# A change to a kernel

A Trainium2 kernel in raw Bass. Each change is traced through the code before it is run; then its result is given, and at the end why.

## The inputs

From the reference program:

~~~python
D_MODEL = 1024
BATCH = 1
SEQ = 256
DEPTH = 2
GRID_W = 64
CTX_LEN = 256
HEAD_DIM = 64
ATTN_SCALE = HEAD_DIM ** -0.5
BLOCK = 128
N_MIX_HEADS = D_MODEL // HEAD_DIM
A_HEADS = N_MIX_HEADS // 2
A_KV_HEADS = A_HEADS // 4
A_WINDOW = 128
B_HEADS = N_MIX_HEADS - A_HEADS
NA_KH_MAX = 8
NA_KW = 16
NA_QCOLS = 16
NA_KCOLS = 32
C_HEADS = D_MODEL // (2 * HEAD_DIM)
C_VDIM = 2 * HEAD_DIM
ROPE_THETA = 10000.0
ROPE_AXIS_DIM = HEAD_DIM // 2
FF_DIM = 256 * math.ceil(8 * D_MODEL / (3 * 256))
N_EXPERTS = 8
TOP_K = 2
EXPERT_FF = 7 * D_MODEL // 2
LN_EPS = 1e-5
N_EVEN = (DEPTH + 1) // 2
N_ODD = DEPTH // 2
DN_ALPHA = (2 * DEPTH) ** 0.25
DN_BETA = (8 * DEPTH) ** -0.25
MASK_VALUE = -1e30
A_Q = A_HEADS * HEAD_DIM
A_KV = A_KV_HEADS * HEAD_DIM
B_W = B_HEADS * HEAD_DIM
AB_SPLITS = [A_Q, A_Q + A_KV, A_Q + 2 * A_KV, A_Q + 2 * A_KV + B_W, A_Q + 2 * A_KV + 2 * B_W]
AB_IN = A_Q + 2 * A_KV + 3 * B_W
AB_OUT = A_Q + B_W
C_QK = C_HEADS * 2 * HEAD_DIM
~~~

The reference program's inputs, by name, type and shape:

~~~text
x: float32 [1, 256, 1024]
c: float32 [1, 1024]
ctx: float32 [1, 256, 1024]
c_ctx: float32 [1024]
w_mod: float32 [2, 1024, 6144]
b_mod: float32 [2, 6144]
ln_g: float32 [2, 2, 1024]
ln_b: float32 [2, 2, 1024]
w_in_ab: float32 [1, 1024, 2304]
w_out_ab: float32 [1, 1024, 1024]
sink_a: float32 [1, 8]
rpb_b: float32 [1, 8, 15, 31]
w_in_c: float32 [1, 1024, 3072]
w_out_c: float32 [1, 1024, 1024]
lam_c: float32 [1, 4, 64]
subln_c: float32 [1, 128]
w_ffn_up: float32 [1, 1024, 5632]
w_ffn_down: float32 [1, 2816, 1024]
w_router: float32 [1, 1024, 8]
w_exp_up: float32 [1, 8, 1024, 7168]
w_exp_down: float32 [1, 8, 3584, 1024]
~~~

## The kernel

This version passes the check below. Parts that the changes do not touch are left out, as marked.

~~~python
import math
from contextlib import ExitStack
import numpy as np
import concourse.bass as bass
from concourse import mybir
F32 = mybir.dt.float32
F32R = mybir.dt.float32r
U32 = mybir.dt.uint32
I32 = mybir.dt.int32
ALU = mybir.AluOpType
ACT = mybir.ActivationFunctionType
AX = mybir.AxisListType
P = 128
D = 1024
# ... lines 15 to 17 left out
BLK = 4
# ... lines 19 to 38 left out
SCALE = HD ** -0.5
# ... lines 40 to 47 left out
MRING = 8
# ... lines 49 to 53 left out
NS = 3
BIG = 2 * P
SLOTS = BIG + NS * LANE
# ... lines 57 to 95 left out
def item_constants():
# ... lines 97 to 111 left out
    cm[:, M_3N:M_3N + NE] = NS * n[:NE]
    cm[:, M_NI:M_NI + NI] = n
    for j in range(NS):
        cm[:, M_SLOT + j * NI:M_SLOT + (j + 1) * NI] = NS * n + j
    return cm
def trunk(nc, x, ctx_in, vecs, consts, item_consts, w_mod, ln_g, ln_b, w_in_ab, w_out_ab, sink_a, rpb, w_in_c,
          w_out_c, lam_c, subln, w_up, w_down, w_router, w_eup, w_edown, out):
    ctx = ExitStack()
    with ctx:
        base = 16512
        def sb(name, shape, dt, off):
            return nc.alloc_sbuf_tensor_at(name, shape, dt, offset=base + off)
        def sem(name):
            return ctx.enter_context(nc.semaphore(name))
        K = 1024
        X = sb("X", [P, BLK, D], F32, 0)
# ... lines 128 to 137 left out
        VT = sb("VT", [P, 160], F32, o); o += 640
        ST = sb("ST", [P, KT, LANE], F32, o); o += 1024
        MODC = sb("MODC", [P, DEPTH, 48, 2], F32, o); o += 768
        SINK = sb("SINK", [P, A_HEADS], F32, o); o += 32
        LAMP = sb("LAMP", [P, 4 * HD], F32, o); o += 1024
        SUBC = sb("SUBC", [P, 1], F32, o); o += 32
        SM = sb("SM", [P, 384], F32, o); o += 1536
# ... lines 145 to 169 left out
        GATE = sb("GATE", [P, 2, D], F32, R0 + 64 * K)
# ... lines 171 to 174 left out
        NST = EFT // 4
        up_order = [(0, "g", 0), (0, "g", 1), (1, "g", 0), ("big", "g", 0),
                    (1, "g", 1), (2, "g", 0), (2, "g", 1), ("big", "g", 1),
                    (0, "u", 0), (0, "u", 1), (1, "u", 0), ("big", "u", 0),
                    (1, "u", 1), (2, "u", 0), (2, "u", 1), ("big", "u", 1)]
        order = [(who, what, st, kh) for st in range(NST) for who, what, kh in up_order]
        order += [(who, "d", st, 0) for st in range(NST) for who in (0, 1, "big", 2)]
        order += [(who, "d", st, 1) for st in range(NST) for who in (0, "big", 1)]
        order += [(2, "d", st, 1) for st in range(NST)]
        CPI = len(order)
        BPI = 6 * NST
        SPI = CPI - BPI
        big_at = [q for q, o in enumerate(order) if o[0] == "big"]
        small_at = [q for q, o in enumerate(order) if o[0] != "big"]
        assert CPI % MRING == 0 and len(big_at) == BPI
        FS = sb("FS", [P, KT, NS * LANE], F32, 0)
# ... lines 191 to 196 left out
        BH = sb("BH", [P, 2, CW], F32R, 60 * K)
        RAWA = sb("RAWA", [P, 4, CW], F32, 76 * K)
        RAWAL = sb("RAWAL", [P, 4, CW], F32R, 76 * K)
# ... lines 200 to 205 stand in the diff
        GS = sb("GS", [P, NS, EFT, LANE], F32, R0 + 40 * K)
        o = R0 + 40 * K + 4 * NS * EFT * LANE
        MT = sb("MT", [P, 2, 512], F32, o); o += 4096
        AF = sb("AF", [P, 2, 512], F32, o); o += 4096
        TL = sb("TL", [P, 2, 4, BIG], F32R, o - 8192)
        SSIL = sb("SSIL", [P, NS, P], F32, o); o += 4 * NS * P
        assert o <= R0 + 60 * K
        CM = sb("CM", [P, CM_ALL], F32, R0 + 60 * K)
# ... lines 214 to 222 stand in the diff
        MX = lambda g: SM[:, (g % 2) * 8:(g % 2) * 8 + 8]
        MM = lambda g: SM[:, 16 + (g % 2) * 4:20 + (g % 2) * 4]
        NM = lambda g: SM[:, 24 + (g % 2) * 4:28 + (g % 2) * 4]
        SU = lambda g: SM[:, 32 + (g % 2) * 4:36 + (g % 2) * 4]
        SD = lambda g: SM[:, 40 + (g % 2) * 4:44 + (g % 2) * 4]
        SE = lambda g: SM[:, 48 + (g % 2) * 4:52 + (g % 2) * 4]
        RI = lambda g: SM[:, 56 + (g % 2) * 4:60 + (g % 2) * 4]
        LT = SM[:, 64:72]
        LAM = SM[:, 72:73]
        SS = lambda q: SM[:, 256 + 16 * q:264 + 16 * q]
        SR2 = lambda q: SM[:, 264 + 16 * q:272 + 16 * q]
        ST6 = SM[:, 96:144].rearrange("p (b s) -> p b s", b=4)
        MV = SM[:, 144:152].rearrange("p (b s) -> p b s", b=4)
        SV = SM[:, 152:156]
        SQ = SM[:, 156:160]
        RS = SM[:, 160:164]
        NMR = SM[:, 164:168]
        M8 = SM[:, 176:192].rearrange("p (b e) -> p b e", b=2)
        IF = SM[:, 192:208].rearrange("p (b e) -> p b e", b=2)
        DIF, EXD, SUD = SM[:, 208:210], SM[:, 210:212], SM[:, 212:214]
        WTOP = SM[:, 214:218].rearrange("p (b r) -> p b r", b=2)
        OH = SM[:, 288:320].rearrange("p (b r e) -> p b r e", b=2, r=2)
        OHW = SM[:, 320:352].rearrange("p (b r e) -> p b r e", b=2, r=2)
        MASKS = SR[:, 0:16].rearrange("p (b e) -> p b e", b=2)
        MASKP = SR[:, 16:144].rearrange("p (b c) -> p b c", b=2)
        POS = SR[:, 144:288].rearrange("p (b c) -> p b c", b=2)
        KEYC, RANK, PRES0, PRES, NIT, IDXC = (SR[0:NC, 288 + i:289 + i] for i in range(6))
        KEYR, CMPR = SR[0:NC, 296:304], SR[0:NC, 304:312]
# ... lines 251 to 256 stand in the diff
        def mod_row(n):
            if n < MOD_PRE:
                return ROWS_PRE[:, n % 2, :].rearrange("p (j q) -> p j q", j=4)
# ... lines 260 to 271 left out
        for nh in range(2):
# ... lines 273 to 275 left out
        for st in range(FT // 2):
# ... lines 277 to 280 left out
        for nh, u, nk, k0 in units:
# ... lines 282 to 287 left out
        for nh in range(2):
# ... lines 289 to 291 left out
        for nh in range(2):
# ... lines 293 to 424 left out
        s_bused = sem("big_chunk_used")
# ... lines 426 to 437 left out
        s_y = sem("expert_out_copied")
        s_gtp = sem("return_matrix_in_psum")
        s_gtc = sem("return_matrix_ready")
        s_sc2 = sem("scattered_in_psum")
# ... lines 442 to 447 stand in the diff
        s_lame = sem("lambda_exp_done")
        s_dve = sem("vector_chain")
# ... lines 450 to 560 left out
        def expert_raw(q):
            slot = q % MRING
            return RAWA[:, slot, :] if slot < 4 else RAWB[:, slot - 4, :]
        def expert_low(q):
            slot = q % MRING
# ... lines 566 to 580 left out
        def small_used(who, what, st, h, i):
            return s_sused, i * SPI + (SPI + small_at.index(order.index((who, what, st, h))) + 1)
# ... lines 583 to 586 left out
        def _(sp):
# ... lines 588 to 590 left out
            def load_tokens(half):
                cols = slice(half * 512, (half + 1) * 512)
                for b in range(2):
                    sp.dma_start(X[:, b, cols], ctx_in[0, b * P:(b + 1) * P, cols]).then_inc(s_x[half], 16)
                    sp.dma_start(X[:, 2 + b, cols], x[0, b * P:(b + 1) * P, cols]).then_inc(s_x[half], 16)
# ... lines 596 to 637 left out
            for n, (b, half) in enumerate(((2, 0), (2, 1), (3, 0), (3, 1))):
                cols = slice(half * 512, (half + 1) * 512)
                sp.wait_ge(s_fin, n + 1)
                sp.dma_start(out[0, (b - 2) * P:(b - 1) * P, cols], X[:, b, cols]).then_inc(s_out, 16)
# ... lines 642 to 691 left out
        def _(pe):
            mm = nc.tensor.matmul
# ... lines 694 to 700 left out
            def mod_columns(n, bank):
                pe.wait_ge(s_modrow, n + 1)
                for j in range(4):
                    at = (mod_block(n) * 4 + j) * 2
# ... lines 705 to 776 left out
            def h_halves():
                for n, b in enumerate(ln_blocks(0)):
# ... lines 779 to 784 left out
                    for dt in range(KT):
                        bank, at = half_place(1, turn, dt)
# ... lines 787 to 790 left out
            def turn_latents(n):
# ... lines 792 to 796 left out
                for dt in range(KT):
                    bank, at = half_place(2, 0, dt)
# ... lines 799 to 802 left out
            def turn_context(part):
# ... lines 804 to 808 left out
                for dt in range(4 * part, 4 * part + 4):
                    bank, at = half_place(2, 1, dt)
# ... lines 811 to 1124 left out
            def router():
                pe.wait_ge(s_wr, 16)
                for k in (0, 4, 1, 5, 2, 6, 3, 7):
# ... lines 1128 to 1132 left out
                    last = mm(PS[lane:lane + LANE, 4, 0:SEQ], WR[:, k, :], F[:, k, CTX:TOK],
# ... lines 1134 to 1137 left out
                for b in range(2):
                    last = mm(PS[:, 5, b * NE:(b + 1) * NE], LSUM[:, b * P:(b + 1) * P], CM[:, M_SUM:M_SUM + NE],
# ... lines 1140 to 1144 left out
                for b in range(2):
                    mm(PS[0:NC, 3, 8:16], one[:, 0:NC], MASKS[:, b, :], start=(b == 0), stop=(b == 1))
                pe.wait_ge(s_rm, 2)
                for b in range(2):
                    last = mm(PS[0:NC, 3, 0:1], MASKP[:, b, :], one[:, 0:1], start=(b == 0), stop=(b == 1))
                last.then_inc(s_rk, 1)
                mm(PS[:, 2, 0:8], tri, MASKS[:, 0, :], start=True, stop=True)
                mm(PS[:, 2, 8:16], tri, MASKS[:, 1, :], start=True, stop=False)
                mm(PS[:, 2, 8:16], one, MASKS[:, 0, :], start=False, stop=True).then_inc(s_rk, 1)
                pe.wait_ge(s_pr, 1)
                mm(PS[0:NC, 3, 16:24], one[0:NC, 0:NC], CMPR, start=True, stop=True).then_inc(s_nd, 1)
                pe.wait_ge(s_pp, 1)
                mm(PS[0:NC, 3, 24:25], tri[0:NC, 0:NC], PRES, start=True, stop=True).then_inc(s_ix, 1)
                pe.wait_ge(s_isel, 1)
                n = (NS + 1) * NI
                mm(PS[0:1, 3, 32:32 + n], CM[0:NC, M_C:M_C + 1], CHOICE, start=True, stop=True)
                mm(PS[0:1, 3, 72:72 + n], CM[0:NC, M_E:M_E + 1], CHOICE, start=True, stop=True).then_inc(s_tb, 1)
            def gather_small(dt):
                for b in range(2):
                    last = mm(PS[:, 7 if dt < 4 else 6, dt % 4 * NS * LANE:(dt % 4 + 1) * NS * LANE],
                              X[:, 2 + b, dt * P:(dt + 1) * P], SEL[:, b, BIG:SLOTS], start=(b == 0), stop=(b == 1))
                if dt % 4 == 3:
                    last.then_inc(s_gsm, 1)
            def gather_big(dt):
                for b in range(2):
                    last = mm(PS[:, dt // 2, dt % 2 * BIG:(dt % 2 + 1) * BIG], X[:, 2 + b, dt * P:(dt + 1) * P],
# ... lines 1171 to 1173 left out
            def gather(i, dt):
                if dt >= 2:
                    pe.wait_ge(s_gev, i * KT + (dt - 1))
                for b in range(2):
                    last = mm(PS[:, 7 if dt % 2 == 0 else 1, 0:SLOTS], X[:, 2 + b, dt * P:(dt + 1) * P],
                              SEL[:, b, 0:SLOTS], start=(b == 0), stop=(b == 1))
                last.then_inc(s_gat, 1)
            def scatter(b, bank):
                for n in range(2 + NS):
# ... lines 1183 to 1195 stand in the diff
                pe.wait_ge(s_ln, ln_before[3])
                pe.wait_ge(s_gate, 12)
                for dt in range(KT):
# ... lines 1199 to 1202 left out
                def phases(i):
                    first = isinstance(i, int)
                    def big_up(st, what, kh):
# ... lines 1206 to 1210 left out
                        pe.wait_ge(s_blo, i * BPI + (BPI + a + 1))
# ... lines 1212 to 1218 left out
                        last.then_inc(s_bused, 1)
                    def small_up(st, j, what, kh):
                        n = 6 * st + 3 * (what == "u") + j
                        q = order.index((j, what, st, kh))
                        if kh == 0:
                            if n >= 2:
                                pe.wait_ge(s_sev, i * (6 * NST) + (n - 1))
                            elif not first:
                                pe.wait_ge(s_y, i * 10 + (6 + j))
                        pe.wait_ge(*expert_landed(q, i))
                        w = kview("m", expert_raw(q))
                        for k in range(4):
                            last = mm(PS[k * LANE:(k + 1) * LANE, 4 + n % 2, :],
# ... lines 1232 to 1234 left out
                    def small_turn(n):
# ... lines 1236 to 1238 left out
                        if n % 2 == 1:
                            if n == 7:
                                pe.wait_ge(s_bga, i * (2 * NST) + 2)
                            elif n in (9, 11, 15):
                                pe.wait_ge(s_gtc, i * 3 + {9: 1, 11: 2, 15: 3}[n])
# ... lines 1244 to 1247 left out
                        for ht in range(4):
                            last = nc.tensor.transpose(PS[:, turn_bank(n), ht * P:(ht + 1) * P],
                                                       SST[:, n % 3, ht * P:(ht + 1) * P], ident)
# ... lines 1251 to 1269 left out
                    def big_down(nh, st):
# ... lines 1271 to 1275 left out
                        pe.wait_ge(s_blo, i * BPI + (BPI + a + 1))
                        wh, wl = kview("m", BH[:, a % 2, :]), kview("m", expert_low(big_at[a]))
                        for k in range(4):
                            for s in range(2):
                                sl = slice(s * P, (s + 1) * P)
# ... lines 1281 to 1287 stand in the diff
                            if st == 0 and j < 2:
                                pe.wait_ge(s_sev, i * (6 * NST) + (6 * NST - 1 + j))
                            if st == 0 and j == 2:
# ... lines 1291 to 1296 stand in the diff
                            last = mm(PS[k * LANE:(k + 1) * LANE, 4 + j, :], GS[:, j, st * 4 + k, :], w[:, k, :],
                                      start=(st == 0), stop=(st == NST - 1))
                        last.then_inc(s_sused, 1)
                    def up():
# ... lines 1301 to 1304 left out
                        for st in range(NST):
# ... lines 1306 to 1313 left out
                            if st == 0 and not first:
                                pe.wait_ge(s_y, i * 10 + 10)
                                scatter(0, 6)
# ... lines 1317 to 1328 left out
                            if st == 0 and not first:
                                pe.wait_ge(s_sadd, i * (6 * NST) + 2)
                                scatter(1, 6)
# ... lines 1332 to 1341 left out
                                back_turn(1)
                            small_up(st, 2, "u", 1)
                            big_up(st, "u", 1)
# ... lines 1345 to 1371 stand in the diff
                                    pe.wait_ge(s_selb, i + 2)
                                    pe.wait_ge(s_myd, i * 4 + 2)
                                gather(i + 1, 2 * st)
# ... lines 1375 to 1387 stand in the diff
                phases(0)[0]()
                with pe.Fori(0, last_i) as i:
                    phases(i)[1](True)
# ... lines 1391 to 1404 left out
        def _(act):
# ... lines 1406 to 1417 left out
            def mod_row_out(n, bank):
                act.wait_ge(s_modused, 2 * n + 2)
                fn(mod_row(n), PS[:, bank, :].rearrange("p (j q) -> p j q", j=4), ACT.Copy)\
# ... lines 1421 to 1425 left out
            def modulate_first(half):
                act.wait_ge(s_xt, 4 * half + 4)
                act.wait_ge(s_modc, half + 1)
                for dt in (4 * half + 2, 4 * half + 3):
                    for s, lo in ((1, 0), (0, CTX)):
                        last = fn(F[:, dt, lo:lo + 256], F[:, dt, lo:lo + 256], ACT.Identity,
                                  bias=MODC[:, 0, dt, s:s + 1], scale=MODC[:, 0, 8 + dt, s:s + 1])
# ... lines 1433 to 1443 left out
            def h_phase(h):
                l, seg = h // 2, 3 * (h % 2)
                act.wait_ge(s_modc, 4 + MOD_ATT)
                for dt in range(KT):
                    act.wait_ge(s_hps, h_before[h] + dt + 1)
                    for s, lo in ((1, 0), (0, CTX)):
                        if h == 3 and s == 1:
                            continue
                        last = fn(F[:, dt, lo:lo + 256], PS[:, dt % 4, lo:lo + 256], ACT.Identity,
                                  bias=MODC[:, l, seg * 8 + dt, s:s + 1],
                                  scale=MODC[:, l, (seg + 1) * 8 + dt, s:s + 1])
                    last.then_inc(s_hf, 1)
            def h_router():
                act.wait_ge(s_modf, 1)
                act.wait_ge(s_hps, h_before[3] + 3)
                for dt in range(4):
                    fn(F[:, dt, CTX:TOK].rearrange("p (b q) -> p b q", b=2), PS[:, 0:2, dt * P:(dt + 1) * P],
                       ACT.Identity, bias=MODF[:, 0, dt:dt + 1], scale=MODF[:, 1, dt:dt + 1]).then_inc(s_hf, 1)
# ... lines 1462 to 1480 left out
            def attention0():
                gs = groups[0]
                def exps(gi, b, j):
# ... lines 1484 to 1486 left out
                    fn(probs0(gi)[:, j, 0:nk], probs0(gi)[:, j, 0:nk], ACT.Exp, bias=NM(gi)[:, j:j + 1],
# ... lines 1488 to 1517 left out
            def attention1():
                def exps(i):
                    gi = NG0 + i
                    for j in range(4):
                        act.wait_ge(s_nm, NG0 + 4 * i + j + 1)
                        fn(S[:, gi % 2, j, :], PS[:, S1_BANKS[j], :], ACT.Exp, bias=NM(gi)[:, j:j + 1],
                           scale=SCALE, accum_out=SU(gi)[:, j:j + 1]).then_inc(s_exp, 1)
# ... lines 1525 to 1529 left out
                def squares(i):
                    q, g = i // 4, i % 4
                    act.wait_ge(s_osb, i + 1)
                    for h in range(2):
                        at = 2 * g + h
                        fn(TQ[:, :], osb1(q)[:, at * P:(at + 1) * P], ACT.Square,
                           accum_out=SS(q)[:, at:at + 1]).then_inc(s_sqa, 1)
# ... lines 1537 to 1540 left out
                def block_hi(q):
                    b = 2 + q
                    for half in range(2):
                        act.wait_ge(s_otp, 2 * q + half + 1)
                        fn(HH[:, half * 4:half * 4 + 4, b * P:(b + 1) * P],
                           PS[:, turn1_bank(q, half), :].rearrange("p (j q) -> p j q", j=4), ACT.Copy,
                           scale=SUBC[:, :]).then_inc(s_oth, 1)
# ... lines 1548 to 1582 left out
            def modulate(h, turn, dts):
                l, seg = h // 2, 3 * (h % 2)
                half, toks = half_tokens(h, turn)
                for dt in dts:
                    act.wait_ge(s_hps, h_before[h] + turn * KT + min(dt // 2 * 2 + 2, KT))
                    bank, at = half_place(h, turn, dt)
                    fn(F[:, dt, toks], PS[:, bank, at:at + CTX], ACT.Identity,
                       bias=MODC[:, l, seg * 8 + dt, 1 - half:2 - half],
                       scale=MODC[:, l, (seg + 1) * 8 + dt, 1 - half:2 - half]).then_inc(s_hf, 1)
# ... lines 1592 to 1608 left out
            def norm_router():
                for i, b in enumerate(ln_blocks(2)):
# ... lines 1611 to 1613 left out
                    fn(X[:, b, :], X[:, b, :], ACT.Identity, bias=NMR[:, b:b + 1], scale=RS[:, b:b + 1])\
# ... lines 1615 to 1673 left out
            def gathered(i, dt):
                act.wait_ge(s_gat, i * KT + (dt + 1))
                ps = PS[:, 7 if dt % 2 == 0 else 1, 0:SLOTS]
                shift, scale = MODC[:, 1, 24 + dt, 0:1], MODC[:, 1, 32 + dt, 0:1]
                fn(FE[:, dt, :], ps[:, 0:BIG], ACT.Identity, bias=shift, scale=scale)
                fn(FS[:, dt, :], ps[:, BIG:SLOTS], ACT.Identity, bias=shift, scale=scale).then_inc(s_gev, 1)
# ... lines 1680 to 1683 left out
            def out_one(j, nh, i):
                if j == "big":
                    act.wait_ge(s_bused, i * BPI + (4 * NST + (nh + 1) * NST))
                    for s in range(2):
                        fn(YA[:, s, :], PS[:, 2 * nh + s, :], ACT.Copy).then_inc(s_y, 1)
# ... lines 1689 to 1694 stand in the diff
                last = fn(FS[:, dt, :], PS[:, 7 if dt < 4 else 6, dt % 4 * NS * LANE:(dt % 4 + 1) * NS * LANE],
                          ACT.Identity, bias=MODC[:, 1, 24 + dt, 0:1], scale=MODC[:, 1, 32 + dt, 0:1])
                if dt % 4 == 3:
# ... lines 1698 to 1700 left out
            for kh in range(2):
                for dt in (4 * kh, 4 * kh + 1):
                    act.wait_ge(s_gat, 4 * kh + 2)
                    fn(FE[:, dt, :], PS[:, dt // 2, dt % 2 * BIG:(dt % 2 + 1) * BIG], ACT.Identity,
                       bias=MODC[:, 1, 24 + dt, 0:1], scale=MODC[:, 1, 32 + dt, 0:1]).then_inc(s_gev, 2)
# ... lines 1706 to 1708 left out
            def phases(i):
                def big_hi(a):
                    act.wait_ge(*expert_landed(big_at[a], i))
                    if a >= 2 or not isinstance(i, int):
                        act.wait_ge(s_bused, i * BPI + (a - 1))
                    fn(BH[:, a % 2, :], expert_raw(big_at[a]), ACT.Copy).then_inc(s_bhi, 1)
                def big_silu(st):
                    act.wait_ge(s_bused, i * BPI + (4 * st + 2))
# ... lines 1717 to 1724 left out
                def big_product_hi(n):
                    st = n % NST
                    act.wait_ge(s_bused, i * BPI + (4 * NST + max(n - 1, 0)))
# ... lines 1728 to 1730 left out
                def small_copy(st, at):
                    n = 6 * st + at
                    act.wait_ge(*small_used(at % 3, "gu"[at // 3], st, 1, i))
                    if n >= 3:
                        act.wait_ge(s_stp, i * (6 * NST) + (n - 2))
                    fn(SST[:, n % 3, :], PS[:, 4 + n % 2, :], ACT.Copy).then_inc(s_sev, 1)
# ... lines 1737 to 1739 left out
                def back_copy(part):
                    act.wait_ge(s_gtp, i * 3 + (part + 1))
                    n = 2 if part < 2 else 1
                    fn(BACK[:, 2 * part:2 * part + n, :],
                       PS[:, 6, 0:n * 2 * P].rearrange("p (n q) -> p n q", n=n), ACT.Copy).then_inc(s_gtc, 1)
# ... lines 1745 to 1769 left out
                    big_product_hi(0)
                def down(more):
                    for nh in range(2):
# ... lines 1773 to 1782 stand in the diff
                                big_copy(NST - 1, 0)
                                big_copy(NST - 1, 1)
# ... lines 1785 to 1790 stand in the diff
                    out_one(1, 1, i)
                    out_one("big", 1, i)
                    for dt in range(KT):
# ... lines 1794 to 1796 left out
                    out_one(2, 1, i)
# ... lines 1798 to 1808 left out
        def _(dve):
# ... lines 1810 to 1814 left out
            def link(ins):
                ins.then_inc(chain_sem[0], 1)
                chain[0] += 1
                dve.wait_ge(chain_sem[0], term[0] + chain[0])
            def split(upto):
                for c in range(done[0], min(upto, C_MOE)):
                    dve.wait_ge(s_hi, c + 1)
                    n = width(c)
                    v.tensor_tensor(WL[:, c % 2, 0:n], raw("weight", c)[:, 0:n], WH[:, c % 2, 0:n].bitcast(F32),
                                    ALU.subtract).then_inc(s_lo, 1)
# ... lines 1825 to 1828 left out
            for l in range(DEPTH):
                for seg in (1, 4):
                    at = VT[:, l * 48 + seg * 8:l * 48 + seg * 8 + 8]
                    link(v.tensor_scalar(at, at, 1.0, None, ALU.add))
            mod_batches = [0]
            def mod_columns(n0, n1, bank):
# ... lines 1835 to 1838 left out
                ps = PS[:, bank, nb * 2:ne * 2].rearrange("p (n s) -> p n s", s=2)
                v.tensor_tensor(MODC[:, l, nb:ne, :], ps, VT[:, l * 48 + nb:l * 48 + ne].unsqueeze(2)
                                .to_broadcast([P, ne - nb, 2]), ALU.add).then_inc(s_modc, 1)
            def first_columns(half, bank):
# ... lines 1843 to 1845 left out
                v.tensor_tensor(pick(MODC[:, 0, 0:16, :].rearrange("p n s -> p (n s)"), 2), pick(PS[:, bank, 0:32], 2),
                                pick(VT[:, 0:16], 1).to_broadcast([P, 2, 4, 2]), ALU.add).then_inc(s_modc, 1)
            def first_split(half):
                for j in range(4):
                    dt = 4 * half + j
                    if j < 2:
                        for s, lo in ((1, 0), (0, CTX)):
                            last = v.tensor_scalar(F[:, dt, lo:lo + 256], F[:, dt, lo:lo + 256], MODC[:, 0, 8 + dt, s:s + 1],
# ... lines 1854 to 1858 left out
                    v.tensor_tensor(HL[:, dt, :], F[:, dt, :], HH[:, dt, :].bitcast(F32),
                                    ALU.subtract).then_inc(s_hr, 1)
# ... lines 1861 to 1872 left out
            prod = SM[:, 240:368].rearrange("p (a c) -> p a c", a=2)
            link(v.tensor_tensor(prod, lp[:, :, 0, :], lp[:, :, 1, :], ALU.mult))
            v.reduce_sum(LT[:, 0:2], prod, AX.X).then_inc(s_lam, 1)
# ... lines 1876 to 1882 left out
            def fold(l, seg, j):
                g, b = (VT[:, 112 + 8 * (2 * j + r):120 + 8 * (2 * j + r)].unsqueeze(2).to_broadcast([P, KT, 2])
                        for r in range(2))
                shift, scale = (MODC[:, l, 8 * (seg + r):8 * (seg + r + 1), :] for r in range(2))
                tmp = SM[:, 368:384].rearrange("p (k s) -> p k s", s=2)
                link(v.tensor_tensor(tmp, scale, b, ALU.mult))
                link(v.tensor_tensor(shift, shift, tmp, ALU.add))
                return v.tensor_tensor(scale, scale, g, ALU.mult)
            def h_split(h, turn, ks):
                    half, toks = half_tokens(h, turn)
                    for k in ks:
                        dve.wait_ge(s_hf, h_before[h] + turn * KT + k + 2)
                        link(v.tensor_copy(HH[:, k:k + 2, toks], F[:, k:k + 2, toks]))
                        v.tensor_tensor(HL[:, k:k + 2, toks], F[:, k:k + 2, toks],
                                        HH[:, k:k + 2, toks].bitcast(F32), ALU.subtract).then_inc(s_hr, 1)
# ... lines 1898 to 1914 left out
            def attention0():
# ... lines 1916 to 1918 left out
                def front(gi, b, g):
                    nk = n_keys(0, b)
                    two = b >= 2
                    for j in range(4):
# ... lines 1923 to 1927 left out
                        if two:
                            add = CN[:, C_MA + (b - 2) * SEQ:C_MA + (b - 1) * SEQ] if g < 2 else \
                                BIAS[:, b - 2, 4 * (g - 2) + j, :]
                            v.tensor_tensor_reduce(out=probs0(gi)[:, j, CTX:TOK], in0=PS[:, u % 2, CTX:TOK], in1=add,
                                                   scale=SCALE, scalar=-3e38, op0=ALU.add, op1=ALU.max,
# ... lines 1933 to 1966 left out
                def block_lo(i):
# ... lines 1968 to 1970 left out
                    v.tensor_tensor(HL[:, 2 * g:2 * g + 2, b * P:(b + 1) * P],
                                    PS[:, 4 + i % 2, 0:256].rearrange("p (j q) -> p j q", j=2),
                                    hd.bitcast(F32), ALU.subtract).then_inc(s_otr, 1)
# ... lines 1974 to 1990 left out
            def attention1():
# ... lines 1992 to 2027 left out
                def block_lo(q):
                    b = 2 + q
                    for half in range(2):
                        dve.wait_ge(s_oth, NG0 + 2 * q + half + 1)
                        dst = slice(half * 4, half * 4 + 4)
                        v.scalar_tensor_tensor(HL[:, dst, b * P:(b + 1) * P],
                                               PS[:, turn1_bank(q, half), :].rearrange("p (j q) -> p j q", j=4),
                                               SUBC[:, :], HH[:, dst, b * P:(b + 1) * P].bitcast(F32),
                                               ALU.mult, ALU.subtract).then_inc(s_otr, 1)
# ... lines 2037 to 2057 left out
            def residual_block(p, nh, b, between=None):
# ... lines 2059 to 2066 left out
                gate = GATE3[:, half] if p == 3 else GATE[:, b // 2, half]
# ... lines 2068 to 2079 left out
            def scale(p, n):
# ... lines 2081 to 2109 left out
            def norm_router():
# ... lines 2111 to 2113 left out
                def scale(b):
# ... lines 2115 to 2128 left out
            def fold_router():
                g, b = (VT[:, 112 + 8 * (4 + r):120 + 8 * (4 + r)] for r in range(2))
                shift, scale = (MODC[:, 1, 8 * (3 + r):8 * (4 + r), 0] for r in range(2))
                link(v.tensor_tensor(MODF[:, 0, :], scale, b, ALU.mult))
                v.tensor_tensor(MODF[:, 0, :], MODF[:, 0, :], shift, ALU.add)
                v.tensor_tensor(MODF[:, 1, :], scale, g, ALU.mult).then_inc(s_modf, 1)
# ... lines 2135 to 2163 left out
            def product_lo(i):
# ... lines 2165 to 2168 left out
                v.tensor_tensor(down_lo(i)[:, 0:nk, :], GT[:, k0:k0 + nk, :], down_hi(i)[:, 0:nk, :].bitcast(F32),
                                ALU.subtract).then_inc(s_gl, 1)
# ... lines 2171 to 2204 left out
            v.memset(SM[:, 244:245], 0.0).then_inc(s_blo, BPI)
            v.memset(SM[:, 245:246], 0.0).then_inc(s_y, 10)
            v.memset(SM[:, 246:247], 0.0).then_inc(s_sused, SPI)
# ... lines 2208 to 2220 left out
            v.tensor_tensor(DIF, M8[:, :, 1], M8[:, :, 0], ALU.subtract).then_inc(s_gx, 1)
# ... lines 2222 to 2227 left out
            link(v.reduce_sum(RANK, CMPR, AX.X))
            v.tensor_scalar(CMPR, CM[0:NC, M_NI:M_NI + NE], RANK, PRES0, ALU.is_le, ALU.mult).then_inc(s_pr, 1)
            v.tensor_scalar(CHOICE[:, NS * NI:], CM[0:NC, M_NI:M_NI + NI], RANK, CM[0:NC, M_T0:M_T0 + 1],
# ... lines 2231 to 2238 left out
            link(v.reduce_sum(NIT, KEYR, AX.X))
# ... lines 2240 to 2246 left out
            v.tensor_scalar(CHOICE[:, 0:NS * NI], CM[0:NC, M_SLOT:M_SLOT + NS * NI], IDXC, PRES,
# ... lines 2248 to 2250 left out
            n = (NS + 1) * NI
# ... lines 2252 to 2256 left out
            def select(i, ready=None):
# ... lines 2258 to 2260 left out
                for b in range(2):
                    for j in range(NS):
# ... lines 2263 to 2270 left out
            def select_weighted(i):
                c, e = slot_loads(i, TC, NC), slot_loads(i, TE, NE - 1)
                dve.wait_ge(s_gat, i * KT + KT)
                for b in range(2):
                    v.tensor_scalar(SEL[:, b, 0:BIG], CM[:, M_IOTA:M_IOTA + BIG], POS[:, b, bass.ds(c[3], 1)],
                                    GW[:, b, bass.ds(e[3], 1)], ALU.is_equal, ALU.mult)
                    for j in range(NS):
# ... lines 2278 to 2281 left out
            def gathered_lo(i, kh):
                dve.wait_ge(s_heh, i * 2 + (kh + 1))
                half = slice(4 * kh, 4 * kh + 4)
                v.tensor_tensor(LE[:, half, :], FE[:, half, :], HE[:, half, :].bitcast(F32),
                                ALU.subtract).then_inc(s_he, 1)
            def add_back(part, bank, count):
                dve.wait_ge(s_sc2, count)
                v.tensor_tensor(ACC[part][:, :], ACC[part][:, :], PS[:, bank, :], ALU.add).then_inc(s_myd, 1)
            def blend(n, nh):
                b, half = 2 + n, slice(nh * 512, (nh + 1) * 512)
                if (n, nh) == (0, 0):
                    dve.wait_ge(s_myd, last_i * 4 + 4 - 2)
                    dve.wait_ge(s_gate, 12)
                link(v.tensor_tensor(TMP3[:, :], ACC[2 * n + nh][:, :], GATE3[:, half], ALU.mult))
# ... lines 2296 to 2309 stand in the diff
                    link(v.tensor_tensor(half, half, PS[:, (7, 1)[n], :], ALU.add))
                    link(v.bn_stats(ST6[:, n, 6:12], half))
                    link(v.bn_aggr(MV[:, n, :], ST6[:, n, :]))
                    v.tensor_scalar(SV[:, n:n + 1], MV[:, n, 1:2], EPS, None, ALU.add).then_inc(s_var, 1)
                dve.wait_ge(s_lnr3, 32)
                for n in range(2):
                    xb = X[:, 2 + n, :]
                    link(v.scalar_tensor_tensor(xb, xb, MV[:, n, 0:1], LNR3[:, 0, :], ALU.subtract, ALU.mult))
                    dve.wait_ge(s_std, 11 + n)
                    link(v.reciprocal(RS[:, n:n + 1], SQ[:, n:n + 1]))
                    for h in range(2):
                        cols = slice(h * 512, (h + 1) * 512)
                        v.scalar_tensor_tensor(X[:, 2 + n, cols], X[:, 2 + n, cols], RS[:, n:n + 1], LNR3[:, 1, cols],
# ... lines 2323 to 2339 left out
            v.tensor_tensor(expert_low(big_at[0]), expert_raw(big_at[0]), BH[:, 0, :].bitcast(F32), ALU.subtract)\
# ... lines 2341 to 2346 left out
            def phases(i):
                first = isinstance(i, int)
                def big_lo(a):
                    dve.wait_ge(s_bhi, i * BPI + (a + 1))
                    v.tensor_tensor(expert_low(big_at[a]), expert_raw(big_at[a]), BH[:, a % 2, :].bitcast(F32),
                                    ALU.subtract).then_inc(s_blo, 1)
                def big_product(st):
                    dve.wait_ge(s_bused, i * BPI + (4 * st + 4))
# ... lines 2355 to 2359 left out
                def big_product_lo(n):
# ... lines 2361 to 2366 left out
                    v.tensor_tensor(TL[:, n % 2, :, :], GA[:, 4 * st:4 * st + 4, :], TH[:, n % 2, :, :].bitcast(F32),
                                    ALU.subtract).then_inc(s_tl, 1)
                def small_add(n, dst):
                    dve.wait_ge(s_stp, i * (6 * NST) + (n + 1))
                    v.tensor_reduce(dst, PS[:, turn_bank(n), :].rearrange("p (k l t) -> p k t l", k=4, l=4), AX.X, ALU.add)\
# ... lines 2372 to 2403 left out
                    big_product_lo(0)
                    small_product(NST - 1, 2)
                def down(more):
# ... lines 2407 to 2415 stand in the diff
                                add_back(0, 7, i * 4 + 1)
                            if (nh, st) == (1, 2):
                                add_back(2, 0, i * 4 + 2)
                            if not more and nh == 1 and 3 <= st:
                                blend(*((0, 0), (1, 0), (0, 1), (1, 1))[st - 3])
                    if not more:
                        last_sums(i)
                        return
                    if more:
# ... lines 2425 to 2461 left out
~~~

## The check

Each version is built for the chip and then run in the instruction-level simulator with its race detector on. The run must end, and the outputs must be finite and agree with the reference within bounds. A version can fail by a data race, a semaphore race, a deadlock, NaN or inf, wrong values, a read of memory that it has not written, or a refusal by the build. The simulator fills memory that was never written with NaN and refuses most reads of bytes that still belong to an earlier tile. The race detector takes semaphore waits and drains, with what follows from them, as order. Queue order serves between TensorE's matmuls and transposes, except in the row-tile case below; on another engine it does not order a compute instruction's write after an earlier compute instruction's read, whatever the distance. It also counts as data races, when nothing orders them, two engines on one PSUM bank and 32-partition quadrant, reads included; two matmuls from different row tiles of one tiling mode into one bank and quadrant; and two Pool instructions in which different Q7 cores both read or both write the same 16 partitions, the cores being counted from each operand's start partition. A wait on an engine's compute instruction covers its earlier compute instructions. Most reads of SBUF or PSUM bytes last written under another tensor's name are refused, padding included.

## Change 1, to the kernel above

~~~diff
--- before.py
+++ after.py
@@ -200,6 +200,9 @@
         GATE3 = sb("GATE3", [P, D], F32, R0 + 32 * K)
         TMP3 = sb("TMP3", [P, 512], F32, R0 + 36 * K)
         BACK = sb("BACK", [P, 5, 2 * P], F32, 112 * K + 512)
+        BACKR = sb("BACKR", [P, 5, 2 * P], F32R, 112 * K + 512)
+        YLO = sb("YLO", [P, 4, 512], F32R, 0)
+        YG = sb("YG", [P, 4, 512], F32, 0)
         RAWB = sb("RAWB", [P, MRING - 4, CW], F32, R0)
         RAWBL = sb("RAWBL", [P, MRING - 4, CW], F32R, R0)
         LNR3 = sb("LNR3", [P, 2, D], F32, 92 * K)
@@ -214,9 +217,12 @@
         o = R0 + 60 * K + 4 * CM_ALL + (-4 * CM_ALL) % 32
         SR = sb("SR", [P, 368], F32, o); o += 4 * 368
         TAB = sb("TAB", [1, 96], I32, o); o += 4 * 96
-        SST = sb("SST", [P, 3, 512], F32, o); o += 6144
-        YA = sb("YA", [P, 2, 512], F32, o); o += 4096
-        YS = sb("YS", [P, NS, 512], F32, o); o += 6144
+        SST = sb("SST", [P, 3, 512], F32, o)
+        YLX = sb("YLX", [P, 512], F32R, o); o += 6144
+        YA = sb("YA", [P, 2, 512], F32, o)
+        YAH = sb("YAH", [P, 2, 512], F32R, o); o += 4096
+        YS = sb("YS", [P, NS, 512], F32, o)
+        YSH = sb("YSH", [P, NS, 512], F32R, o); o += 6144
         assert o <= R0 + 82624, o - R0
         o = 112 * K + 512 + 5 * 2 * P * 4
         ACC = [sb(f"ACC{i}", [P, 512], F32, at) for i, at in enumerate((108 * K, 110 * K, R0 + 82624, o))]
@@ -251,6 +257,7 @@
         CHOICE = SR[0:NC, 320:320 + (NS + 1) * NI]
         MODF = SM[:, 352:368].rearrange("p (g k) -> p g k", g=2)
         GW = SM[:, 224:240].rearrange("p (b e) -> p b e", b=2)
+        SLOTW = lambda n: SM[:, 368 + n:369 + n]
         PS = ctx.enter_context(nc.psum_tensor("PS", [P, 8, 512], F32))
         fbias = nc.dram_tensor("bias_rows", [B_HEADS * DR, GRID_W, ZL], F32, kind="Internal").ap()
         ident = CN[:, C_ID:C_ID + P]
@@ -442,6 +449,9 @@
         s_myd = sem("expert_out_added")
         s_dve2 = sem("vector_chain_after_experts")
         s_yg = sem("expert_out_gated")
+        s_back01 = sem("back_made_zero_or_one")
+        s_yh = sem("gated_out_hi_ready")
+        s_ylo = sem("weighted_out_lo_ready")
         s_fin = sem("output_half_ready")
         s_out = sem("output_stored")
         s_lam = sem("lambda_exp_input")
@@ -1183,13 +1193,25 @@
                     y = YA[:, n, :] if n < 2 else YS[:, n - 2, :]
                     last = mm(PS[:, bank, :], BACK[:, n, b * P:(b + 1) * P], y, start=(n == 0), stop=(n == 1 + NS))
                 last.then_inc(s_sc2, 1)
+            def scatter_split(bank, b, n, start):
+                hi = YAH[:, n, :] if n < 2 else YSH[:, n - 2, :]
+                lo = YLO[:, n, :] if n < 4 else YLX[:, :]
+                at = BACKR[:, n, b * P:(b + 1) * P]
+                mm(PS[:, bank, :], at, hi, start=start, stop=False)
+                return mm(PS[:, bank, :], at, lo, start=False, stop=(n == 1 + NS))
+            def scatter_first_half(b, bank):
+                for n in range(2 + NS):
+                    last = scatter_split(bank, b, n, n == 0)
+                last.then_inc(s_sc2, 1)
             def scatter_last(sources):
                 for bank, b in ((7, 0), (1, 1)):
                     for n in sources:
-                        y = YA[:, n, :] if n < 2 else YS[:, n - 2, :]
-                        last = mm(PS[:, bank, :], BACK[:, n, b * P:(b + 1) * P], y, start=(n == 0), stop=(n == 1 + NS))
-                    if sources[-1] == 1 + NS:
-                        last.then_inc(s_sc2, 1)
+                        if n == 1 + NS:
+                            mm(PS[:, bank, :], BACKR[:, n, b * P:(b + 1) * P].bitcast(F32), YS[:, n - 2, :], start=False,
+                               stop=True)\
+                                .then_inc(s_sc2, 1)
+                        else:
+                            scatter_split(bank, b, n, n == 0)
             def experts():
                 pe.wait_ge(s_tab, 1)
                 pe.wait_ge(s_sel, 1)
@@ -1281,7 +1303,7 @@
                                 last = mm3(PS[:, 2 * nh + s, :], TH[:, n % 2, k, sl], TL[:, n % 2, k, sl],
                                            wh[:, k, :], wl[:, k, :], st == 0 and k == 0, st == NST - 1 and k == 3)
                         last.then_inc(s_bused, 1)
-                    def small_down(nh, st, j):
+                    def small_down(nh, st, j, more):
                         q = order.index((j, "d", st, nh))
                         if nh == 0:
                             pe.wait_ge(s_smul, i * (3 * NST) + (3 * st + j + 1))
@@ -1291,6 +1313,8 @@
                                 pe.wait_ge(s_bga, i * (2 * NST) + 2 * NST - 1)
                         elif st == 0:
                             pe.wait_ge(s_y, i * 10 + 10 + (1, 2, 5)[j])
+                            if not more:
+                                pe.wait_ge(s_ylo, (1, 2, 5)[j])
                         pe.wait_ge(*expert_landed(q, i))
                         w = kview("m", expert_raw(q))
                         for k in range(4):
@@ -1345,27 +1369,35 @@
                             small_turn(n + 4)
                     def down(more):
                         for st in range(NST):
-                            small_down(0, st, 0)
-                            small_down(0, st, 1)
+                            small_down(0, st, 0, more)
+                            small_down(0, st, 1, more)
                             if st == 0:
                                 small_turn(6 * NST - 1)
                             big_down(0, st)
                             if st == 0:
                                 big_turn(NST - 1, 0)
                                 big_turn(NST - 1, 1)
-                            small_down(0, st, 2)
+                            small_down(0, st, 2, more)
                         for st in range(NST):
-                            small_down(1, st, 0)
-                            small_down(1, st, 1)
+                            small_down(1, st, 0, more)
+                            small_down(1, st, 1, more)
                             big_down(1, st)
                             if st == 1:
                                 pe.wait_ge(s_gtc, i * 3 + 3)
                                 pe.wait_ge(s_y, i * 10 + 15)
-                                scatter(0, 7)
+                                if more:
+                                    scatter(0, 7)
+                                else:
+                                    pe.wait_ge(s_back01, 1)
+                                    pe.wait_ge(s_ylo, 5)
+                                    scatter_first_half(0, 7)
                             if st == 2:
-                                scatter(1, 0)
+                                if more:
+                                    scatter(1, 0)
+                                else:
+                                    scatter_first_half(1, 0)
                         for st in range(NST):
-                            small_down(1, st, 2)
+                            small_down(1, st, 2, more)
                             if more and st < 4:
                                 if st == 0:
                                     pe.wait_ge(s_sel, i + 2)
@@ -1375,13 +1407,13 @@
                                 gather(i + 1, 2 * st + 1)
                             if not more and st == 3:
                                 pe.wait_ge(s_myd, i * 4 + 1)
-                                pe.wait_ge(s_yg, 2)
+                                pe.wait_ge(s_ylo, 7)
                                 scatter_last((0, 1))
                             if not more and st == 5:
-                                pe.wait_ge(s_yg, 4)
+                                pe.wait_ge(s_ylo, 9)
                                 scatter_last((2, 3))
                         if not more:
-                            pe.wait_ge(s_yg, 5)
+                            pe.wait_ge(s_ylo, 10)
                             scatter_last((4,))
                     return up, down
                 last_i = last_load(pe)
@@ -1689,6 +1721,19 @@
                 else:
                     act.wait_ge(*small_used(j, "d", NST - 1, nh, i))
                     fn(YS[:, j, :], PS[:, 4 + j, :], ACT.Copy).then_inc(s_y, 1)
+            def out_first_half(j, i):
+                act.wait_ge(s_back01, 1)
+                if j == "big":
+                    act.wait_ge(s_bused, i * BPI + 5 * NST)
+                    for s in range(2):
+                        fn(YAH[:, s, :], PS[:, s, :], ACT.Identity, bias=SM[:, 373:374], scale=SLOTW(s)).then_inc(s_y, 1)
+                else:
+                    act.wait_ge(*small_used(j, "d", NST - 1, 0, i))
+                    fn(YSH[:, j, :], PS[:, 4 + j, :], ACT.Identity, bias=SM[:, 373:374], scale=SLOTW(2 + j)).then_inc(s_y, 1)
+            def out_last_hi(n):
+                act.wait_ge(s_yg, n + 1)
+                hi = YAH[:, n, :] if n < 2 else YSH[:, n - 2, :]
+                fn(hi, YG[:, n, :], ACT.Identity, bias=SM[:, 373:374], scale=SLOTW(n)).then_inc(s_yh, 1)
             act.wait_ge(s_tab, 1)
             for dt in range(KT):
                 act.wait_ge(s_gsm, dt // 4 + 1)
@@ -1773,10 +1818,11 @@
                         for st in range(NST):
                             n = nh * NST + st
                             if (nh, st) == (1, 0):
-                                out_one(0, 0, i)
-                                out_one(1, 0, i)
-                                out_one("big", 0, i)
-                                out_one(2, 0, i)
+                                for j in (0, 1, "big", 2):
+                                    if more:
+                                        out_one(j, 0, i)
+                                    else:
+                                        out_first_half(j, i)
                             if n + 1 < 2 * NST:
                                 big_hi(4 * NST + n + 1)
                             if n == 0:
@@ -1785,6 +1831,8 @@
                             if n + 1 < 2 * NST:
                                 big_product_hi(n + 1)
                     if not more:
+                        for n in range(4):
+                            out_last_hi(n)
                         fn(SM[:, 247:248], SM[:, 246:247], ACT.Sqrt)
                         return
                     out_one(0, 1, i)
@@ -2296,14 +2344,36 @@
                 link(v.scalar_tensor_tensor(X[:, b, half], X[:, b, half], ALPHA, TMP3[:, :], ALU.mult, ALU.add))
                 if nh == 0:
                     link(v.bn_stats(ST6[:, n, 0:6], X[:, b, half]))
+            def back_weights(i):
+                dve.wait_ge(s_gtc, i * 3 + 3)
+                link(v.memset(SM[:, 373:374], 0.0))
+                link(v.reduce_sum(SM[:, 368:373], BACK[:, :, :], AX.X))
+                v.tensor_scalar(BACKR[:, :, :], BACK[:, :, :], 0.0, None, ALU.not_equal).then_inc(s_back01, 1)
+            def first_half_lo(n, i):
+                dve.wait_ge(s_y, i * 10 + 10 + (3, 4, 1, 2, 5)[n])
+                ps = PS[:, n, :] if n < 2 else PS[:, 2 + n, :]
+                hi = YAH[:, n, :] if n < 2 else YSH[:, n - 2, :]
+                lo = YLO[:, n, :] if n < 4 else YLX[:, :]
+                v.scalar_tensor_tensor(lo, ps, SLOTW(n), hi.bitcast(F32), ALU.mult, ALU.subtract).then_inc(s_ylo, 1)
+            def last_lo(n):
+                dve.wait_ge(s_yh, n + 1)
+                hi = YAH[:, n, :] if n < 2 else YSH[:, n - 2, :]
+                v.scalar_tensor_tensor(YLO[:, n, :], YG[:, n, :], SLOTW(n), hi.bitcast(F32), ALU.mult, ALU.subtract)\
+                    .then_inc(s_ylo, 1)
             def last_sums(i):
                 gate = GATE3[:, 512:1024]
                 dve.wait_ge(s_bused, i * BPI + BPI)
                 for s in range(2):
-                    v.tensor_tensor(YA[:, s, :], PS[:, 2 + s, :], gate, ALU.mult).then_inc(s_yg, 1)
-                for j in range(NS):
+                    v.tensor_tensor(YG[:, s, :], PS[:, 2 + s, :], gate, ALU.mult).then_inc(s_yg, 1)
+                for s in range(2):
+                    last_lo(s)
+                for j in range(NS - 1):
                     dve.wait_ge(*small_used(j, "d", NST - 1, 1, i))
-                    v.tensor_tensor(YS[:, j, :], PS[:, 4 + j, :], gate, ALU.mult).then_inc(s_yg, 1)
+                    v.tensor_tensor(YG[:, 2 + j, :], PS[:, 4 + j, :], gate, ALU.mult).then_inc(s_yg, 1)
+                    last_lo(2 + j)
+                dve.wait_ge(*small_used(NS - 1, "d", NST - 1, 1, i))
+                v.scalar_tensor_tensor(YS[:, NS - 1, :], PS[:, 3 + NS, :], SLOTW(1 + NS), gate, ALU.mult, ALU.mult)\
+                    .then_inc(s_ylo, 1)
                 for n in range(2):
                     half = X[:, 2 + n, 512:1024]
                     dve.wait_ge(s_sc2, i * 4 + 3 + n)
@@ -2407,9 +2477,14 @@
                     for nh in range(2):
                         for st in range(NST):
                             n = nh * NST + st
+                            if (nh, st) == (1, 0) and not more:
+                                for slot in (2, 3, 0, 1, 4):
+                                    first_half_lo(slot, i)
                             if n + 1 < 2 * NST:
                                 big_lo(4 * NST + n + 1)
                                 big_product_lo(n + 1)
+                            if (nh, st) == (0, 1) and not more:
+                                back_weights(i)
                             if (nh, st) == (1, 0) and more:
                                 select(i + 1, i * 3 + 3)
                             if (nh, st) == (1, 1):
~~~

### Trace

1. Hunks in order.
   - Allocations: BACKR aliases BACK. YLO and YG alias bytes 0 to 8191. YLX aliases SST slot 0. YAH and YSH alias YA and YS.
   - SLOTW names SM columns 368 to 372.
   - Three semaphores are added: s_back01, s_yh, s_ylo.
   - PE: scatter_split and scatter_first_half are new, scatter_last is rewritten, small_down takes `more`, and down branches on it.
   - ACT: out_first_half and out_last_hi are new.
   - DVE: back_weights, first_half_lo and last_lo are new, last_sums is rewritten, and the calls sit in down.

2. Sizes. EXPERT_FF is 3584, so EFT is 28 and NST is 7. LANE is 32 (ST is 1024 bytes over KT = 8). FS takes 8*96*4 = 3072 bytes from 0. YLO takes 4*512*4 = 8192 bytes, which is X blocks 0 and 1; X blocks 2 and 3 start at 8192 and stay intact. Lines 191 to 196, which place other expert buffers, are left out. A buffer there that is live late in `down` cannot be excluded. The moved `o +=` keep the old totals, so no space is added.

3. Is the arithmetic the same? Each BACK row is one slot of one item, holding at most one token over both blocks, so `reduce_sum(SM[:, 368:373], BACK...)` gives [P,5] weights. The four 32-row groups of a small slot hold partial sums over k; each group's row still has at most one token. `not_equal` leaves 0 or 1. An empty slot has weight 0. The first half sends w*y as hi+lo, and blend later applies the gate. The second half sends w*gate*y, slot 4 in plain fp32 against the 0/1 matrix. Values agree.

4. back_weights runs at DVE (0,1). It waits `s_gtc, i * 3 + 3`, so ACT has written all five parts of BACK (2+2+1). The previous item's `scatter(0, 6)` and `scatter(1, 6)` read BACK on PE; `back_turn(1)` and the third s_gtp come later on PE, and the third back_copy waits on that, so those reads precede DVE's write. memset and reduce_sum are linked, so the in-place write under BACKR follows the reduce's read. Afterwards the last item reads only BACKR, including `.bitcast(F32)`. No BACK-named read is left in the `not more` path.

5. Columns 368 to 383 served fold's `tmp`, before the experts. MODF ends at 368. Both ACT users wait s_back01, directly or earlier on the queue, which also covers the zero at 373.

6. First half, ACT order 0, 1, big, 2. The increments give s_y = 10i+11, 12, 13, 14, 15. DVE's order is (2,3,0,1,4) with offsets (3,4,1,2,5)[n]: slot 2 waits +1, slot 3 +2, slot 0 +3, slot 1 +4, slot 4 +5. Each matches ACT's write and its finished PSUM read, so the two readers of a bank do not meet.

7. Could PE overwrite a bank while DVE reads it? `small_down(1, 0, j)` now also waits `s_ylo, (1, 2, 5)[j]`. Slot 2 (bank 4) is count 1, slot 3 (bank 5) is 2, slot 4 (bank 6) is 5. big_down(1) uses banks 2 and 3, which DVE is not reading. Bank 0 is rewritten by `scatter_first_half(1, 0)` after s_ylo 5, and bank 1 later still. These waits close the question.

8. Does DVE's new stop at (1,0) starve PE? DVE waits s_y +15, which needs PE's last small_down(0,6,2). big_down(0,6) needs n = 6 lows, issued at DVE n = 5. At n = 6 DVE has also issued lows for n = 7. ACT's out_first_half needs s_back01 from DVE (0,1), already past. PE at (1,0) needs s_ylo, which DVE gives one by one. At (1,1) PE needs s_ylo 5, all issued before DVE's add_back waits for s_sc2. There is no cycle.

9. YLX over SST slot 0: the last transposes read n = 39 (slot 0), 40 (slot 1) and 41 (slot 2), all before the end of PE's nh = 0 work. DVE writes YLX after s_y +15, which follows small_used for (2,"d",6,0). The reads precede it. YLO over FS is ordered by the same chain, since FS is read only by the up matmuls.

10. Second half. `s_bused` at BPI comes after big_down(1,6), hence after both first-half scatters at st 1 and 2; PE has finished reading YLO and YAH. PE had itself waited s_ylo 5, so DVE's own old YLO writes are ordered before YG. YG 0 and 1 raise s_yg to 2. ACT waits n+1, reads YG and writes YAH under s_yh. DVE last_lo waits s_yh n+1 and writes YLO over YG element for element; ACT's YG read is done. Counts reach 7. Slots 2 and 3 repeat after small_used, giving s_yg 3, 4 and s_ylo 8, 9.

11. Slot 4: DVE overwrites YSH slot 2 under the name YS, after small_used(2,"d",6,1), which follows PE's reads. DVE's earlier read of YSH is covered because PE waited s_ylo 5. s_ylo becomes 10. PE reads `YS[:, n - 2, :]` under YS. The name matches the last writer.

12. PE waits 7 at st 3, 9 at st 5 and 10 at the end. Count 7 needs only bigs and ACT. Count 9 needs small 0 and 1, completed in the earlier PE loop. Count 10 needs small 2 at st 6, already issued by PE before the final wait. ACT's four out_last_hi come after its loop, where nothing more is owed to PE. No deadlock appears. The 7 and 1 groups start at n = 0, lie in separate banks and stop at n = 4; each stop increments s_sc2, matching `i * 4 + 3 + n`. Bank 7's earlier first-half sum is drained before `s_myd, i * 4 + 1` passes.

13. Legality: the scatter_split operands are both F32R and written under F32R names by ACT or DVE; the final pair is F32 with F32. first_half_lo and the slot-4 product have one PSUM tensor and one SBUF tensor. In `scatter_split` start is True only on the hi matmul of n = 0, and the lo matmul accumulates. GpSimd is not used. The total semaphore count is left out; three more are added.

14. Weighing: no printed line yields a fault. The riskiest new access is YG and YLO over bytes 0 to 8191 being overwritten while PE may still read first-half YLO; `dve.wait_ge(s_bused, i * BPI + BPI)` closes it. The remaining doubt is the unseen placement of buffers in those bytes. The forecast is a pass.

Verdict before the run: it passes the check (chance of passing: 82 in 100).

### Result

The version passed the check. It also gave the right result on a Trainium2 chip.

## Why change 1 passed

A near version read memory that it had not written, or went out of bounds:

~~~text
RuntimeError: Attempt to read data for sbuf tensor BACK_105 (id: 62) accessed memory that's potentially conflicting with
  - BACKR_106 (line 123, 
~~~

From that version to this one:

~~~diff
--- before.py
+++ after.py
@@ -1208,5 +1208,6 @@
                     for n in sources:
                         if n == 1 + NS:
-                            mm(PS[:, bank, :], BACK[:, n, b * P:(b + 1) * P], YS[:, n - 2, :], start=False, stop=True)\
+                            mm(PS[:, bank, :], BACKR[:, n, b * P:(b + 1) * P].bitcast(F32), YS[:, n - 2, :], start=False,
+                               stop=True)\
                                 .then_inc(s_sc2, 1)
                         else:
~~~

The likeliest break was the name under which the return matrix is read. `back_weights` rewrites those bytes in place through `BACKR[:, :, :]`, after `link(v.reduce_sum(SM[:, 368:373], BACK[:, :, :], AX.X))` has taken the weights. From then on the bytes were last written as BACKR, and the check refuses most reads of bytes last written under another tensor's name. The last product of `scatter_last` is plain fp32 against `YS[:, n - 2, :]`, so it needs an fp32 view; `BACKR[:, n, b * P:(b + 1) * P].bitcast(F32)` gives that view under the writer's name.

The near version differs only there: it read `BACK[:, n, b * P:(b + 1) * P]`, and its message names BACK_105 as conflicting with BACKR_106. The rule comes from the check's text and that message. The bytes, their order and their values are the same in both versions, so the refusal concerns names alone.

The order holds too: `pe.wait_ge(s_back01, 1)` puts PE's reads after the rewrite, and `dve.wait_ge(s_gtc, i * 3 + 3)` puts the rewrite after ACT's copies. `YS` in that product is safe because `last_sums` writes slot 4 under YS just before `s_ylo` reaches 10.

The trace in hindsight. The forecast was right. Step 4 decided it: it names the `.bitcast(F32)` read and finds no BACK-named read left in the `not more` path; step 11 does the same for YS.

The counts of steps 10 to 12 hold: `s_ylo` reaches 5 in the first half, 7 after the two big slots, 9 after small slots 0 and 1, and 10 after the last.

Steps 2 and 9 rested on left-out lines: the buffers placed at the low addresses, and the calls of `small_turn` that are not printed. Step 3's one token per slot is an inference from `select_weighted`, partly left out. The pass settles these for the simulator, and the chip run gave the right result.

To carry over. When a change rewrites a buffer in place through an alias of another dtype, list every later read of those bytes and check that each uses the last writer's name, with a bitcast where the other dtype is needed.
